# A change to a kernel

A Trainium2 kernel in raw Bass. Each change is traced through the code before it is run; then its result is given, and at the end why.

## The inputs

From the reference program:

~~~python
D_MODEL = 2048
BATCH = 1
SEQ = 256
DEPTH = 2
N_A_LAYERS = DEPTH // 2
N_B_LAYERS = DEPTH - N_A_LAYERS
POOL_WINDOWS = (2, 4, 8, 16)
N_POOL_GROUPS = len(POOL_WINDOWS)
POOL_GROUP_DIM = D_MODEL // N_POOL_GROUPS
HEAD_DIM = 128
N_HEADS = D_MODEL // HEAD_DIM
Q_BLOCK = 128
N_GROUPS = 4
EXPERTS_PER_GROUP = 4
N_EXPERTS = N_GROUPS * EXPERTS_PER_GROUP
TOP_K_IN_GROUP = 2
D_FF_EXPERT = D_MODEL // 4
EPS = 1e-6
kernel_name = "hybrid_pool_stickbreak_hmoe"
_drawn_inputs = setup_inputs
def setup_inputs(seed: int = 0) -> dict:
    key = jax.random.key(seed)
    ks = jax.random.split(key, 20)
    f32 = jnp.float32
    D, C, HD, F = D_MODEL, POOL_GROUP_DIM, HEAD_DIM, D_FF_EXPERT
    def nrm(k, shape, fan_in):
        return jax.random.normal(k, shape, f32) * fan_in ** -0.5
    def gain(k, shape):
        return 1.0 + 0.05 * jax.random.normal(k, shape, f32)
    return {
        "x": jax.random.normal(ks[0], (BATCH, SEQ, D), f32),
        "norm_mix": gain(ks[1], (DEPTH, D)),
        "norm_ffn": gain(ks[2], (DEPTH, D)),
        "pool_w": nrm(ks[3], (N_A_LAYERS, N_POOL_GROUPS, C, C), C),
        "pool_scale": gain(ks[4], (N_A_LAYERS, D)),
        "kv_norm": gain(ks[5], (D,)),
        "w_kv": nrm(ks[6], (D, 2 * D), D),
        "k_norm": gain(ks[7], (HD,)),
        "w_q": nrm(ks[8], (N_B_LAYERS, D, D), D),
        "q_norm": gain(ks[9], (N_B_LAYERS, HD)),
        "w_o": nrm(ks[10], (N_B_LAYERS, D, D), D),
        "moe_w_grp": nrm(ks[11], (DEPTH, D, N_GROUPS), D),
        "moe_b_grp": 0.01 * jax.random.normal(ks[12], (DEPTH, N_GROUPS), f32),
        "moe_w_rt": nrm(ks[13], (DEPTH, N_GROUPS, D, EXPERTS_PER_GROUP), D),
        "moe_b_rt": 0.01 * jax.random.normal(ks[14], (DEPTH, N_GROUPS, EXPERTS_PER_GROUP), f32),
        "moe_w_gate": nrm(ks[15], (DEPTH, N_EXPERTS, D, F), D),
        "moe_w_up": nrm(ks[16], (DEPTH, N_EXPERTS, D, F), D),
        "moe_w_down": nrm(ks[17], (DEPTH, N_EXPERTS, F, D), F),
    }
def setup_inputs(seed=0):
    import zlib
    import numpy as np
    out = dict(_drawn_inputs(seed))
    spreads = {}
    factors = {'k_norm': 3.891, 'q_norm': 3.918, 'moe_b_grp': 5.177, 'moe_b_rt': 4.401}
    for name, (base, spread) in spreads.items():
        noise = np.random.default_rng([zlib.crc32(name.encode()), seed]).standard_normal(out[name].shape)
        drawn = base * np.exp(spread * noise) if base else spread * noise
        out[name] = __import__('jax').numpy.asarray(drawn.astype(out[name].dtype))
    for name, factor in factors.items():
        out[name] = (out[name] * factor).astype(out[name].dtype)
    return out
~~~

## The kernel

This version passes the check below. Parts that the changes do not touch are left out, as marked.

~~~python
from contextlib import ExitStack
import numpy as np
import concourse.bass as bass
from concourse import mybir
F32 = mybir.dt.float32
BF16 = mybir.dt.bfloat16
I32 = mybir.dt.int32
ALU = mybir.AluOpType
ACT = mybir.ActivationFunctionType
AX_X = mybir.AxisListType.X
P = 128
SEQ = 256
D = 2048
NT = SEQ // P
KD = D // P
NG = 4
GD = D // NG
WINDOWS = (2, 4, 8, 16)
HD = 128
NH = D // HD
HG = NH // NG
EXP = 16
EPG = EXP // NG
FF = 512
KF = FF // P
CAP = 64
NPAIR = EXP // 2
NBLK = 4
BLK = D // NBLK
# ... lines 30 to 44 stand in the diff
PLACES = {m: place_of(m) for m in range(AHEAD)}
# ... lines 46 to 54 stand in the diff
BIG = 1e30
F32R = mybir.dt.float32r
ZC = SEQ + P
C_ID, C_TRI, C_IOTA = 0, 128, 256
C_TIE = C_IOTA + CAP
C_STACK = C_TIE + 16
C_EARLY = C_STACK + 20
C_NSUF, C_NONE, C_ADD = C_EARLY, C_EARLY + 128, C_EARLY + 256
C_END = C_ADD + ZC
REACH = 16
BAND = P + REACH + P
V_MIX, V_Q, V_KV, V_FFN, V_HEAD, V_END = 0, 16, 32, 48, 80, 82
def constant_table():
    c = np.zeros((P, C_END), np.float32)
    row, col = np.arange(P)[:, None], np.arange(P)[None, :]
    c[:, C_ID:C_ID + P] = row == col
    c[:, C_TRI:C_TRI + P] = row < col
    c[:, C_NSUF:C_NSUF + P] = -(row >= col).astype(np.float32)
    c[:, C_NONE:C_NONE + P] = -1.0
    seen = (row < col).astype(np.float32)
    c[:, C_ADD:C_ADD + ZC] = (np.concatenate([seen, np.ones((P, P), np.float32), seen], 1) - 1.0) * BIG
    c[:, C_IOTA:C_IOTA + CAP] = np.arange(1, CAP + 1)
    c[:, C_TIE:C_TIE + 16] = [-2.0 ** -126 if j < e else 0.0 for e in range(4) for j in range(4)]
    c[:, C_STACK:C_STACK + 20] = row % 32 == np.arange(20)
    return c
def band_table():
    src, dst = np.arange(SEQ)[:, None], np.arange(SEQ)[None, :]
    out = np.zeros((P, NG, BAND), np.float32)
    for g, w in enumerate(WINDOWS):
        m = ((src <= dst) & (src > dst - w)) / np.minimum(dst + 1, w) - (src == dst)
        out[:, g, :P + REACH], out[:, g, P + REACH:] = m[:P, :P + REACH], m[P:, P:]
    return out.reshape(P, NG * BAND)
def build(nc, x, norm_mix, norm_ffn, pool_w, pool_scale, kv_norm, w_kv, k_norm, w_q, q_norm, w_o,
          w_grp, b_grp, w_rt, b_rt, w_gate, w_up, w_down, table, bands, out):
    with ExitStack() as ctx:
# ... lines 90 to 93 left out
        ring = sb("ring", [P, SLOTS, 2048])
# ... lines 95 to 114 left out
        KB = 1024
        ARENA = -(-nc.sbuf_base // 32) * 32
        sb("arena", [P, 102 * KB // 4])
        def at(offset, name, shape, dt=F32):
            return nc.alloc_sbuf_tensor_at(name, shape, dt, offset=ARENA + offset)
        xs = at(0, "xs", [P, 2, KD, SEQ], F32R)
        ws = at(32 * KB, "ws", [P, UNIT_BUFS, 2, 2, BLK], F32R)
# ... lines 122 to 124 left out
        vec_rows = at(101 * KB, "vec_rows", [V_END, P])
        route_rows = at(74 * KB, "route_rows", [5 * KD, 2, 4 * P])
        gain_rows = at(78 * KB, "gain_rows", [4, 8 * P])
        bias_row = at(65 * KB, "bias_row", [1, 2, 20])
        one_row = at(101 * KB + 512, "one_row", [1, P])
        scale_src = at(82 * KB, "scale_src", [1, NG, 2 * BLK])
        scale_012 = at(66 * KB, "scale_012", [P, NG - 1, BLK])
        scale_3 = at(90 * KB, "scale_3", [P, BLK])
        scale_rows = [scale_012[:, 0, :], scale_012[:, 1, :], scale_012[:, 2, :], scale_3[:, :]]
        xr = at(56 * KB, "xr", [P, 8, SEQ])
        xr_all = at(56 * KB, "xr_all", [P, KD, SEQ])
        parts = at(72 * KB, "parts", [P, 3, NT, D], BF16)
        rest = at(96 * KB, "rest", [P, NT, BLK])
        junk = at(100 * KB, "junk", [P, BLK], BF16)
        oT = at(56 * KB, "oT", [P, NH, SEQ])
        kT = at(72 * KB, "kT", [P, HG, SEQ])
        qT = at(76 * KB, "qT", [P, HG, SEQ])
        vrow = at(80 * KB, "vrow", [P, NT, HG * HD])
        raw = at(84 * KB, "raw", [P, NT, HG, HD])
        lnk = at(88 * KB, "lnk", [P, HG, ZC])
        soft = at(94 * KB, "soft", [P, HG, ZC])
        att = soft
        squares = at(100 * KB, "squares", [P, HG, HD])
        junk_att = at(88 * KB, "junk_att", [P, D])
        y_hi = at(0, "y_hi", [P, NBLK, BLK], F32R)
        xg = at(8 * KB, "xg", [P, 2, KD, CAP])
        silu_g = at(16 * KB, "silu_g", [CAP, FF])
        hid = at(18 * KB, "hid", [CAP, FF])
# ... lines 153 to 159 stand in the diff
        gate_rest = at(26 * KB + 384, "gate_rest", [P, NT, EXP])
        gate_parts = at(26 * KB + 512, "gate_parts", [P, NT, EXP, 3], BF16)
        side = at(27 * KB, "side", [P, NT, 2, 6], BF16)
        y_lo3 = at(23 * KB, "y_lo3", [P, BLK], F32R)
        y_lo012 = at(96 * KB, "y_lo012", [P, 3, BLK], F32R)
        y_lo = [y_lo012[:, 0, :], y_lo012[:, 1, :], y_lo012[:, 2, :], y_lo3[:, :]]
        member = at(27 * KB + 512, "member", [P, NT, EXP], BF16)
        gate = at(27 * KB + 768, "gate", [P, NT, EXP])
        slot_of = at(28 * KB, "slot_of", [P, NT, EXP])
        over_gate = at(28 * KB + 256, "over_gate", [P, NT, EXP])
        route5 = at(28 * KB + 512, "route5", [P, 4, NT, 5, 4])
# ... lines 171 to 177 stand in the diff
        last_y_hi = at(56 * KB, "last_y_hi", [P, NBLK, BLK], F32R)
        last_y_lo = at(64 * KB, "last_y_lo", [P, NBLK, BLK], F32R)
        last_putT = at(98 * KB, "last_putT", [P, SEQ], F32R)
        ident = const[:, C_ID:C_ID + P]
        tri = const[:, C_TRI:C_TRI + P]
        iota = const[:, C_IOTA:C_IOTA + CAP]
        tie = const[:, C_TIE:C_TIE + 16].rearrange("p (e j) -> p e j", e=4)
        ps = ctx.enter_context(nc.psum_tensor("ps", [P, 8, 512], F32))
        lg_ps = ps[:, 4, 0:40].rearrange("p (t e) -> p t e", t=NT)
        ahead = ps[:, 4, 40:200].rearrange("p (r e j) -> p r e j", e=4, j=4)
        beaten = ps[:, 4, 200:360].rearrange("p (r e j) -> p r e j", e=4, j=4)
        place = ps[:, 4, 360:400].rearrange("p (t r e) -> p t r e", t=NT, r=5)
        FIRST_SCALES = ps[0:CAP, 5, 506:512]
        slot_loaded = [sem(f"slot_loaded{j}") for j in range(SLOTS)]
        extra_loaded = [sem(f"extra_loaded{j}") for j in range(EXTRA + EARLY)]
        slot_read = sem("slot_read")
        x_loaded = [sem(f"x_loaded{t}") for t in range(NT)]
        table_loaded = sem("table_loaded")
        band_loaded = sem("band_loaded")
        route_loaded = sem("route_loaded")
        late_loaded = sem("late_loaded")
        ssq_done = sem("ssq_done")
        ms_done = sem("ms_done")
        pool_step = sem("pool_step")
        rs_done = sem("rs_done")
        band_done = sem("band_done")
        vec_turned = sem("vec_turned")
        vec_done = sem("vec_done")
        ones_done = sem("ones_done")
        turned = sem("turned")
# ... lines 208 to 213 left out
        unit_used = sem("unit_used")
# ... lines 215 to 224 left out
        mid_done = [sem(f"mid_done{t}") for t in range(NT)]
        lo_done = [sem(f"lo_done{t}") for t in range(NT)]
        route_mm = sem("route_mm")
# ... lines 228 to 245 left out
        over = [{n: sem(f"over{l}_{n}") for n in
                 ("rows", "xr", "loaded", "gu", "silu", "hid", "turned", "hidT", "down", "added")}
# ... lines 248 to 280 left out
        def slot(n):
            return ring[:, n % SLOTS, :]
# ... lines 283 to 288 left out
        for m in range(NPAIR * PAIR_SLOTS):
            if m < AHEAD and PLACES[m][0] != "ring":
                kind, j = PLACES[m]
                EXTRA_OF[m] = (EXTRA + j if kind == "early" else j, use_of(m))
# ... lines 293 to 300 left out
            if n < START_ATT:
                return slot_read, expert_loads_read(0, n)
            if n < START_O:
                return unit_lo, UNIT_ATT + 2 * (n - START_ATT) + 2
            if n < START_MOE[1]:
                return unit_lo, UNIT_O + 2 * (n - START_O) + 2
            return slot_read, expert_loads_read(1, n)
        WIDE_FROM = 4
        seconds = [START_MOE[l] + RING_OF[SLOTS * e + m] for l in range(2) for e in range(2 * WIDE_FROM, EXP - 2)
                   for m in range(1, SLOTS, 2)]
        signals, count_of = [0] * SLOTS, {}
        for n in range(START_MOE[1] + MOE_SLOTS):
            if n not in seconds:
                signals[n % SLOTS] += 16
            count_of[n] = signals[n % SLOTS]
        def slot_in(eng, n, i=0, per=0):
            eng.wait_ge(slot_loaded[n % SLOTS], count_of[n] + i * (16 * per // SLOTS))
        w_gate_v = w_gate.rearrange("l e (h p j) f -> l e h p j f", h=2, p=P)
        w_up_v = w_up.rearrange("l e (h p j) f -> l e h p j f", h=2, p=P)
        w_down_v = w_down.rearrange("l e (h p j) d -> l e h p j d", h=2, p=P)
        w_down_cols = w_down.rearrange("l e (k p) (c d) -> l e c p k d", p=P, c=NBLK)
        def block_of(w, l, e, q):
            return w[l, e, q // 2][:, 4 * (q % 2):4 * (q % 2) + 4, :]
        w_kv_v = w_kv.rearrange("(k p) (b c) -> b p k c", p=P, c=BLK)
        w_q_v = w_q[0].rearrange("(k p) (b c) -> b p k c", p=P, c=BLK)
        w_o_v = w_o[0].rearrange("(k p) (b c) -> b p k c", p=P, c=BLK)
        pool_w_v = pool_w[0].rearrange("g (k p) c -> g p k c", p=P)
        WARM_START, WARM_BANDS, WARM_ROUTE, WARM_PICK, WARM_UNITS = 56, 16, 16, 6, 4
# ... lines 329 to 335 stand in the diff
            return max(u for u in range(LAST_UNITS[l]) if u % UNIT_BUFS == b) + 1
        MIX_BANKS = (4, 2)
        PUT_BANKS = ((4, 5), (2, 3), (4, 5), (6, 7))
        X_BANKS = (2, 3, 0, 1, 2, 3, 6, 7)
        LAST_DOWN = (16, 20)
        HALF = BLK // 2
        LAST = EXP - 1
        def last_y_ps(c, h):
            return ps[CAP * h:CAP * h + CAP, 1, 0:HALF] if c % 2 == 0 else ps[CAP * h:CAP * h + CAP, 0, HALF:2 * HALF]
        def in_tiles(s, t, c):
            half = parts[:, s, t, c // 2 * 1024:(c // 2 + 1) * 1024].rearrange("q (j p) -> q j p", j=8)
            return half[:, :, 64 * (c % 2):64 * (c % 2) + 64]
        def rest_tiles(t):
            return rest[:, t].rearrange("q (j p) -> q j p", j=8)
        def resid_tiles(t, c):
            return resid[:, t, c * BLK:(c + 1) * BLK].rearrange("q (p j) -> q j p", j=8)
        def resid_top(t, c):
            return resid[:, t, c * BLK:(c + 1) * BLK].bitcast(BF16).rearrange("q (p j h) -> q j p h", j=8, h=2)[:, :, :, 1]
        def rest_top(t):
            return rest[:, t].bitcast(BF16).rearrange("q (j p h) -> q j p h", j=8, h=2)[:, :, :, 1]
        block = ctx.enter_context(nc.Block())
        @block.sync
        def _(sp):
            def load(n, src, dst=None, i=0, per=0):
                if n >= SLOTS:
                    before, value = when_read(n - SLOTS)
                    sp.wait_ge(before, value + i * per * (2 if before is unit_lo else 1))
                sp.dma_start(four(n) if dst is None else dst, src).then_inc(slot_loaded[n % SLOTS], 16)
            def expert_load(l, e, m):
                if m < 8:
                    return block_of((w_gate_v, w_up_v)[m % 2], l, e, m // 2)
                return w_down_v[l, e, (m - 8) // 2][:, m % 2, :]
            def two_slots(n, e, l, m):
                both = ring[:, n % SLOTS:n % SLOTS + 2, :]
                if m < 8:
                    both, src = both.rearrange("p a (j f) -> p (a j) f", j=4), (w_gate_v, w_up_v)[m // 2 % 2][l, e, m // 4]
                else:
                    src = w_down_v[l, e, (m - 8) // 2]
                sp.dma_start(both, src).then_inc(slot_loaded[n % SLOTS], 16)
            def ring_view(n, m):
                return four(n) if m < 8 else slot(n)
            def moe(l):
                n0 = START_MOE[l]
                for m in ISSUE_ORDER[l] + list(range(FIRST, AHEAD)):
# ... lines 380 to 385 stand in the diff
                            sp.wait_ge(unit_used, last_use(l, (1, 2, 0)[j]))
                        elif j == WS_EXTRA:
                            sp.wait_ge(route_mm, 4 * l + 1)
                        elif j >= EXTRA:
                            sp.wait_ge(unit_used, XS_HALF_READ[l])
                        elif l:
                            sp.wait_ge(xs_lo, 16 + 3)
                        else:
                            sp.wait_ge(resid_added, 8)
                        row = EXTRA_BUFS[j]
                        sp.dma_start(row.rearrange("p (k c) -> p k c", k=4) if part < 8 else row,
                                     expert_load(l, e, part)).then_inc(extra_loaded[j], 16)
                    else:
                        n = n0 + RING_OF[m]
                        load(n, expert_load(l, e, part), ring_view(n, part))
                n1 = n0 + RING_OF[AHEAD]
                def free(e, m):
                    sp.wait_ge(slot_read, SLOTS * (EXP * l + e - 1) + m + 1)
                def one_slot(n, e, m):
                    free(e, m)
                    sp.dma_start(ring_view(n, m), expert_load(l, e, m)).then_inc(slot_loaded[n % SLOTS], 16)
                for m in range(SLOTS):
                    n = n1 + m
                    load(n, expert_load(l, 2 * PEELED, m), ring_view(n, m))
                with sp.Fori(2 * PEELED + 1, 2 * WIDE_FROM) as e:
                    for m in range(SLOTS):
                        one_slot(n1 + m, e, m)
                with sp.Fori(2 * WIDE_FROM, LAST - 1) as e:
                    for m in range(0, SLOTS, 2):
# ... lines 415 to 417 left out
                for p in range(PAIR_SLOTS):
                    n = n2 + p
                    free(LAST - 1, p)
                    if p < LAST_DOWN[0]:
                        sp.dma_start(four(n), expert_load(l, LAST - 1 + p // 8, p % 8)).then_inc(slot_loaded[n % SLOTS], 16)
                    elif p < LAST_DOWN[1]:
                        sp.dma_start(slot(n), expert_load(l, LAST - 1, p - 8)).then_inc(slot_loaded[n % SLOTS], 16)
# ... lines 425 to 427 left out
                count = sp.value_load(flags[0:1, l:l + 1], min_val=0, max_val=SEQ)
                with sp.If(count > CAP):
# ... lines 430 to 436 left out
                    with sp.Fori(1, EXP) as e:
                        sp.wait_ge(over[l]["down"], NT * e)
                        again(e)
                    sp.wait_ge(over[l]["down"], NT * EXP)
# ... lines 441 to 449 left out
            sp.dma_start(scale_src[:, :, 0:BLK], pool_scale.rearrange("a (g c) -> a g c", g=NG)).then_inc(scale_loaded, 16)
# ... lines 451 to 461 left out
            def group(g, n, i):
                for kind, src in enumerate((w_kv_v[g], w_q_v[g], w_kv_v[g + NG])):
                    for q in range(4):
                        load(n + 4 * kind + q, src[:, 4 * q:4 * q + 4, :], None, i, SLOTS)
# ... lines 466 to 473 left out
            for m in range(8):
# ... lines 475 to 479 left out
                sp.dma_start(out[0, t * P:(t + 1) * P, c * BLK:(c + 1) * BLK],
                             resid[:, t, c * BLK:(c + 1) * BLK]).then_inc(stored, 16)
            sp.wait_ge(stored, 16 * 8)
        @block.gpsimd
        def _(pool):
# ... lines 485 to 487 left out
            def left(l, c):
                if l + c:
                    pool.wait_ge(lo_done[1], NBLK * l + c)
                    pool.wait_ge(mid_done[1], NBLK * l + c)
# ... lines 492 to 494 left out
            def third(l, c, t):
                pool.wait_ge(rest_done[t], NBLK * l + c + 1)
                nc.gpsimd.tensor_tensor(in_tiles(2, t, c), rest_tiles(t), rest_top(t),
                                        ALU.subtract).then_inc(lo_done[t], 1)
# ... lines 499 to 509 left out
            for g in range(NG):
                if g == NG - 1:
                    pool.wait_ge(scale_spread, g)
                nc.gpsimd.partition_broadcast(scale_rows[g], scale_src[0:1, g, 0:BLK]).then_inc(scale_spread, 1)
# ... lines 514 to 531 left out
        def _(act):
# ... lines 533 to 535 left out
            def unit(u, n, h, gain=None, used=True, i=0, per_u=0, per_n=0):
# ... lines 537 to 540 left out
                if gain is None:
# ... lines 542 to 547 left out
            def square(l, c, t):
# ... lines 549 to 551 left out
                nc.scalar.activation(junk[:, :], resid[:, t, c * BLK:(c + 1) * BLK], ACT.Square,
# ... lines 553 to 566 left out
            def logits_out(l):
                act.wait_ge(route_mm, 4 * l + 1)
                nc.scalar.activation(logitsT[:, :], ps[:, 6, 0:SEQ], ACT.Copy).then_inc(hidT_done, 1)
            def second(l, c, t):
                act.wait_ge(rest_done[t], NBLK * l + c + 1)
                nc.scalar.activation(in_tiles(1, t, c), rest_top(t), ACT.Copy).then_inc(mid_done[t], 1)
            def moe(l, between=None):
# ... lines 574 to 579 left out
                def expert_in(i, b):
# ... lines 581 to 585 left out
                    nc.scalar.activation(hidT[:, b], ps[:, 1 - b, 0:KF * CAP].rearrange("p (k s) -> p k s", k=KF),
# ... lines 587 to 591 left out
                def pair(i):
                    for b in range(2):
                        expert_in(i, b)
                        if b == 0:
                            nc.scalar.activation(putT[:, :], ps[:, 1, SEQ:2 * SEQ], ACT.Copy).then_inc(putT_done, 1)
# ... lines 597 to 601 left out
                def last_pairs(between=None):
                    pair(NPAIR - 2)
                    for b in range(2):
# ... lines 605 to 609 left out
                        nc.scalar.activation(hidT[:, b], ps[:, 0, 0:KF * CAP].rearrange("p (k s) -> p k s", k=KF),
                                             ACT.Copy).then_inc(hidT_done, 1)
                        if b == 0:
                            nc.scalar.activation(last_putT[:, :], ps[:, 0, SEQ:2 * SEQ], ACT.Copy).then_inc(putT_done, 1)
# ... lines 614 to 623 left out
                    if between is not None:
                        between()
                    act.wait_ge(mix_done, 8 * NPAIR * (l + 1) - 1)
                    nc.scalar.activation(resid[:, 0, 3 * BLK:], ps[:, PUT_BANKS[3][0], :], ACT.Copy).then_inc(row0_added, 1)
                act.wait_ge(route_dve, 3 * (l + 1))
                count = act.value_load(flags[0:1, l:l + 1], min_val=0, max_val=SEQ)
                with act.If(count > CAP):
                    last_pairs()
                    with act.Fori(0, EXP) as e:
                        for t in range(NT):
# ... lines 634 to 637 left out
                            nc.scalar.activation(o_hidT[:, :, :], ps[:, 2, :].rearrange("p (k s) -> p k s", k=KF),
                                                 ACT.Copy).then_inc(over[l]["hidT"], 1)
                    act.wait_ge(over[l]["added"], 4 * NT * EXP)
                    if between is not None:
# ... lines 642 to 653 left out
            def pooled_hi(b):
                act.wait_ge(turned, b + 1)
                for k in range(2):
                    last = nc.scalar.activation(xs[:, 0, 2 * b + k, :], ps[:, BAND_BANKS[b], k * SEQ:(k + 1) * SEQ], ACT.Copy,
# ... lines 658 to 842 left out
        def _(dve):
# ... lines 844 to 850 left out
            def unit(u, n, h, gain=None, i=0, per_u=0):
                dve.wait_ge(unit_hi, u + 1 + i * per_u)
                b = u % UNIT_BUFS
                src = four(n)[:, 2 * h:2 * h + 2, :]
                if gain is None:
                    nc.vector.tensor_tensor(ws[:, b, 1], src, ws[:, b, 0].bitcast(F32), ALU.subtract).then_inc(unit_lo, 1)
                else:
                    for k in range(2):
                        last = nc.vector.scalar_tensor_tensor(
                            out=ws[:, b, 1, k, :], in0=src[:, k, :], scalar=vecs[:, gain + k:gain + k + 1],
                            in1=ws[:, b, 0, k, :].bitcast(F32), op0=ALU.mult, op1=ALU.subtract)
                    last.then_inc(unit_lo, 1)
            def left(l, c, t):
                if l + c:
                    dve.wait_ge(lo_done[t], NBLK * l + c)
                    dve.wait_ge(mid_done[t], NBLK * l + c)
# ... lines 867 to 869 left out
            def third(l, c):
                dve.wait_ge(rest_done[0], NBLK * l + c + 1)
                nc.vector.tensor_tensor(in_tiles(2, 0, c), rest_tiles(0), rest_top(0),
                                        ALU.subtract).then_inc(lo_done[0], 1)
# ... lines 874 to 882 left out
            def moe(l, between=None):
# ... lines 884 to 886 left out
                dve.wait_ge(route_mm, 4 * l + 2)
# ... lines 888 to 913 left out
                dve.wait_ge(route_mm, 4 * l + 3)
# ... lines 915 to 987 left out
                dve.wait_ge(route_mm, 4 * l + 4)
# ... lines 989 to 992 left out
                def add_rows(i):
                    for m in range(8):
                        c, t = m // 2, m % 2
                        dve.wait_ge(mix_done, 8 * NPAIR * l + 8 * i + m + 1)
                        rb = resid[:, t, c * BLK:(c + 1) * BLK]
                        nc.vector.tensor_tensor(rb, rb, ps[:, 4 + t, :], ALU.add).then_inc(resid_added, 1)
                def pair(i, before=None):
                    if before is not None:
# ... lines 1001 to 1017 left out
                def last_pairs(between=None):
# ... lines 1019 to 1035 left out
                    def last_y(c):
                        for h in range(2):
                            cols = slice(h * HALF, (h + 1) * HALF)
                            dve.wait_ge(y_hi_done, NBLK * ((EXP + 1) * l + LAST) + 2 * c + h + 1)
                            nc.vector.tensor_tensor(last_y_lo[CAP:2 * CAP, c, cols], last_y_ps(c, h),
                                                    last_y_hi[CAP:2 * CAP, c, cols].bitcast(F32),
                                                    ALU.subtract).then_inc(y_lo_done, 1)
                    def last_add(c, t):
                        dve.wait_ge(mix_done, 8 * NPAIR * l + 8 * i + 2 * c + t + 1)
                        rb = resid[:, t, c * BLK:(c + 1) * BLK]
# ... lines 1046 to 1056 left out
                    if between is not None:
# ... lines 1058 to 1061 left out
                most_count = dve.value_load(flags[0:1, l:l + 1], min_val=0, max_val=SEQ)
                with dve.Fori(1, NPAIR - 2) as i:
                    pair(i, i - 1)
                with dve.If(most_count > CAP):
# ... lines 1066 to 1075 left out
                    with dve.Fori(0, EXP) as e:
                        for t in range(NT):
# ... lines 1078 to 1081 left out
                            dve.wait_ge(over[l]["down"], NT * e + t + 1)
                            for c in range(NBLK):
                                rb = resid[:, t, c * BLK:(c + 1) * BLK]
# ... lines 1085 to 1088 left out
                    if between is not None:
# ... lines 1090 to 1101 left out
            def pooled_lo(b):
                dve.wait_ge(xs_hi, b + 1)
                for k in range(2):
                    last = nc.vector.scalar_tensor_tensor(
                        out=xs[:, 1, 2 * b + k, :], in0=ps[:, BAND_BANKS[b], k * SEQ:(k + 1) * SEQ],
# ... lines 1107 to 1120 left out
            def mixed_in(g, t):
# ... lines 1122 to 1128 left out
                rb = resid[:, t, g * BLK:(g + 1) * BLK]
# ... lines 1130 to 1303 left out
            for c in range(NBLK):
# ... lines 1305 to 1307 left out
                for t in range(NT):
# ... lines 1309 to 1312 left out
                    rb = resid[:, t, c * BLK:(c + 1) * BLK]
# ... lines 1314 to 1330 left out
        def _(pe):
            mm = nc.tensor.matmul
            def unit(u, tiles, first, last_unit, free=None, i=0, per_u=0, bank=4):
                pe.wait_ge(unit_lo, u + 1 + i * per_u)
                b = u % UNIT_BUFS
                for t in range(NT):
                    if first and free is not None:
                        free(t)
                    for j, k in enumerate(tiles):
                        cols = slice(t * P, (t + 1) * P)
                        for n, (px, pw) in enumerate(((0, 0), (0, 1), (1, 0))):
                            last = mm(ps[:, bank + t, :], xs[:, px, k, cols], ws[:, b, pw, j, :],
# ... lines 1343 to 1346 left out
            def turn_block(l, c, tiles=(0, 1)):
# ... lines 1348 to 1356 left out
                for j in range(4):
                    k = 4 * c + j
                    for t in tiles:
                        col = (j % 2) * SEQ + t * P
# ... lines 1361 to 1364 left out
            def route_block(l, c):
# ... lines 1366 to 1368 left out
                for j in range(4):
# ... lines 1370 to 1373 left out
                    last = mm(ps[32 * j:32 * j + 32, 6, 0:SEQ], w_route[:, col:col + 32], xr[:, 4 * (c % 2) + j, :],
                              start=(c == 0), stop=(c == NBLK - 1))
                if c == NBLK - 1:
                    last.then_inc(route_mm, 1)
            def keep_clock(n, bank=3):
                for _ in range(n):
                    for c in (0, P):
                        mm(ps[:, bank, c:c + P], counters[:, 1, :], counters[:, 1, :], start=True, stop=True)
            def moe(l, between=None):
# ... lines 1383 to 1386 left out
                for t in range(NT):
                    last = mm(ps[:, 7, 32 * t:32 * t + 20], logitsT[:, t * P:(t + 1) * P],
                              const[:, C_STACK:C_STACK + 20], start=True, stop=True)
                last.then_inc(route_mm, 1)
# ... lines 1391 to 1393 left out
                mm(ps[:, 7, 64:80], before, member[:, 0, :], start=True, stop=True)
                mm(ps[:, 7, 80:96], every, member[:, 0, :], start=True, stop=False)
                mm(ps[:, 7, 80:96], before, member[:, 1, :], start=False, stop=True).then_inc(route_mm, 1)
                mm(ps[:, 5, 0:EXP], every, member[:, 0, :], start=True, stop=False)
                mm(ps[:, 5, 0:EXP], every, member[:, 1, :], start=False, stop=True).then_inc(route_mm, 1)
                keep_clock(WARM_PICK)
                def gather_scales(e, rows=None):
                    for t in range(NT):
                        last = mm(ps[0:CAP, e, 506:512] if rows is None else rows, pick[:, t, e, :], side[:, t, e, :], start=(t == 0),
                                  stop=(t == NT - 1))
                    last.then_inc(scales_gathered, 1)
                def gather(e, tiles):
                    for k in tiles:
                        for s in range(3):
                            for t in range(NT):
                                last = mm(ps[:, 6 + k // 8, (k % 8) * CAP:(k % 8 + 1) * CAP],
                                          parts[:, s, t, k * P:(k + 1) * P], pick[:, t, e, :],
                                          start=(s == 0 and t == 0), stop=(s == 2 and t == NT - 1))
                        if k % 8 == 7:
                            last.then_inc(gathered, 1)
                def gather_quarter(q):
                    bank, at = 6 + q % 2, (q // 2) * 4 * CAP
                    for j in range(4):
                        k = 4 * q + j
                        for s in range(3):
                            for t in range(NT):
                                last = mm(ps[:, bank, at + j * CAP:at + (j + 1) * CAP],
                                          parts[:, s, t, k * P:(k + 1) * P], pick[:, t, 0, :],
                                          start=(s == 0 and t == 0), stop=(s == 2 and t == NT - 1))
                    last.then_inc(gathered if q % 2 else quarter_gathered, 1)
                PICKS = NPAIR * l
                XG = EXP * l
                pe.wait_ge(hi_done, 8 * (l + 1))
                for t in range(NT):
                    pe.wait_ge(mid_done[t], NBLK * (l + 1))
                    pe.wait_ge(lo_done[t], NBLK * (l + 1))
                pe.wait_ge(pick_done, PICKS + 1)
                gather_quarter(0)
                gather_quarter(1)
                def wide(i):
                    return isinstance(i, int) and WIDE_FROM <= i < NPAIR - 1
                def loaded(i, b, m, loop=None):
                    if isinstance(i, int) and i < PEELED:
# ... lines 1437 to 1443 stand in the diff
                    else:
                        first = i if loop is None else loop
                        n = n0 + RING_OF[AHEAD] + PAIR_SLOTS * (first - PEELED) + SLOTS * b + m
                        if n not in seconds:
                            if loop is None:
                                slot_in(pe, n)
                            else:
                                slot_in(pe, n, i - loop, PAIR_SLOTS)
                    return slot(n)
                def gate_up(i, b, q, loop):
                    if wide(i if loop is None else loop):
                        at = (4 * (q // 2) + q % 2, 4 * (q // 2) + 2 + q % 2)
                    else:
                        at = (2 * q, 2 * q + 1)
                    return [loaded(i, b, m, loop).rearrange("p (k c) -> p k c", k=4) for m in at]
                def blocks_read(i, q, loop):
                    return 4 * (q % 2) if wide(i if loop is None else loop) else 2
                def down_rows(rows, k):
                    return rows[:, :].rearrange("s (h p j) -> s h j p", h=2, j=2)[:, k // 2, k % 2, :]
                def put_rows(i, m):
                    c, t = m // 2, m % 2
                    if t == 0:
                        pe.wait_ge(y_lo_done, NBLK * ((EXP + 1) * l + 2 * i + 1) + c + 1)
                    pe.wait_ge(resid_added, add0 + 8 * i + m - 1)
                    mm(ps[:, 4 + t, :], putT[:, t * P:(t + 1) * P], y_hi[:, c, :], start=True, stop=False)
                    mm(ps[:, 4 + t, :], putT[:, t * P:(t + 1) * P], y_lo[c], start=False, stop=True).then_inc(mix_done, 1)
                def put_last(c):
                    done = NBLK * ((EXP + 1) * l + LAST) + 2 * c + 2
# ... lines 1472 to 1475 left out
                    for t in range(NT):
                        mm(ps[:, banks[t], :], last_putT[:, t * P:(t + 1) * P], last_y_hi[:, c, :],
                           start=not (c == 3 and t == 0), stop=False)
                        mm(ps[:, banks[t], :], last_putT[:, t * P:(t + 1) * P], last_y_lo[:, c, :], start=False,
                           stop=True).then_inc(mix_done, 1)
                def pair(i, before=None, loop=None):
                    for b in range(2):
                        quarters = b == 0 and before is None
# ... lines 1484 to 1488 left out
                        for q in range(4):
# ... lines 1490 to 1494 left out
                            for j in range(4):
                                k = 4 * q + j
                                for h in range(2):
                                    last = mm(ps[CAP * h:CAP * h + CAP, b, :], xg[:, b, k, :], both[h][:, j, :],
# ... lines 1499 to 1501 left out
                            if b == 0 and before is not None:
                                put_rows(before, 2 * q)
                                put_rows(before, 2 * q + 1)
                            if quarters and q == 1:
                                gather_quarter(2)
                                gather_quarter(3)
                            if b == 0 and before is None and q == 2:
                                pe.wait_ge(side_done, PICKS + 1)
                                gather_scales(0, FIRST_SCALES)
                        if b == 1:
                            pe.wait_ge(pick_done, PICKS + i + 2)
                            pe.wait_ge(side_done, PICKS + i + 2)
                        gather_scales(1 - b)
                        gather(1 - b, range(TURN_AT))
                        pe.wait_ge(slot_scale_done, XG + 2 * i + b + 2)
                        pe.wait_ge(hid_done, EXP * l + 2 * i + b + 1)
                        if b == 0:
                            for t in range(NT):
                                mm(ps[:, 1, SEQ + t * P:SEQ + (t + 1) * P], pick[:, t].rearrange("p e s -> p (e s)"),
                                   ident_b[:, :], start=True, stop=True)
                        else:
                            gather(0, range(TURN_AT, TURN_AT + 1))
                        for k in range(KF):
                            last = nc.tensor.transpose(ps[:, 1 - b, k * CAP:(k + 1) * CAP], down_rows(hid, k),
                                                       const[0:CAP, C_ID:C_ID + CAP])
                        last.then_inc(hid_turned, 1)
                        gather(1 - b, range(TURN_AT + b, KD))
                        pe.wait_ge(hidT_done, (EXP + 1) * l + 2 * i + b + 2)
                        if b == 1:
                            pe.wait_ge(y_lo_done, NBLK * ((EXP + 1) * l + 2 * i + 1))
                        for k in range(KF):
# ... lines 1533 to 1540 stand in the diff
                    def gate_up_block(b, q):
                        both = [loaded(i, 0, 8 * b + 2 * q + h).rearrange("p (k c) -> p k c", k=4) for h in range(2)]
                        for j in range(4):
                            k = 4 * q + j
                            for h in range(2):
                                last = mm(ps[CAP * h:CAP * h + CAP, b, :], xg[:, b, k, :], both[h][:, j, :],
                                          start=(k == 0), stop=(k == KD - 1))
                        last.then_inc(slot_read, 2)
                    def hidden_turned(b):
                        pe.wait_ge(hid_done, EXP * l + LAST + b)
                        for t in range(0 if b else NT):
                            mm(ps[:, 0, SEQ + t * P:SEQ + (t + 1) * P], pick[:, t].rearrange("p e s -> p (e s)"),
                               ident_b[:, :], start=True, stop=True)
                        for k in range(KF):
                            rows = down_rows(hid, k) if b == 0 else hid[:, k * P:(k + 1) * P]
                            last = nc.tensor.transpose(ps[:, 0, k * CAP:(k + 1) * CAP], rows, const[0:CAP, C_ID:C_ID + CAP])
                        last.then_inc(hid_turned, 1)
                    pe.wait_ge(xg_done, 2 * (XG + LAST - 1) + 1)
                    pe.wait_ge(hidT_done, (EXP + 1) * l + LAST)
                    for q in range(4):
                        if q == 2:
                            pe.wait_ge(xg_done, 2 * (XG + LAST - 1) + 2)
                        gate_up_block(0, q)
                        put_rows(i - 1, 2 * q)
                        put_rows(i - 1, 2 * q + 1)
                    gather_scales(1)
                    gather(1, range(KD))
                    hidden_turned(0)
                    pe.wait_ge(slot_scale_done, XG + LAST + 1)
                    for q in range(4):
# ... lines 1571 to 1573 left out
                        if q == 2:
                            pe.wait_ge(resid_added, add0 + 8 * (NPAIR - 1))
                            mm(ps[:, PUT_BANKS[3][0], :], ident, resid[:, 0, 3 * BLK:], start=True, stop=False)
                    pe.wait_ge(hidT_done, (EXP + 1) * l + LAST + 1)
                    for k in range(KF):
                        down = loaded(i, 0, LAST_DOWN[0] + k)
                        for c in range(NBLK):
                            h = c % 2
                            last = mm(ps[CAP * h:CAP * h + CAP, 2 + c // 2, :], hidT[:, 0, k, :],
                                      down[:, c * BLK:(c + 1) * BLK], start=(k == 0), stop=(k == KF - 1))
# ... lines 1584 to 1588 left out
                    for c in range(NBLK):
                        down = loaded(i, 0, LAST_DOWN[1] + c).rearrange("p (k c) -> p k c", k=KF)
                        if c >= 2:
                            pe.wait_ge(y_lo_done, NBLK * ((EXP + 1) * l + LAST) + 2 * (c - 1))
                        for k in range(KF):
                            for h in range(2):
                                last = mm(last_y_ps(c, h), hidT[:, 1, k, :], down[:, k, h * HALF:(h + 1) * HALF],
                                          start=(k == 0), stop=(k == KF - 1))
# ... lines 1597 to 1599 left out
                    if between is not None:
# ... lines 1601 to 1604 left out
                count = pe.value_load(flags[0:1, l:l + 1], min_val=0, max_val=SEQ)
# ... lines 1606 to 1614 left out
                def overflow():
# ... lines 1616 to 1619 left out
                    for t in range(NT):
                        for k in range(KD):
                            for part in range(3):
                                last = mm(ps[:, 4 * t + k // 4, (k % 4) * P:(k % 4 + 1) * P],
                                          parts[:, part, t, k * P:(k + 1) * P], ident_b[:, :], start=(part == 0),
                                          stop=(part == 2))
# ... lines 1626 to 1628 left out
                    with pe.Fori(0, EXP) as e:
                        pe.wait_ge(o["loaded"], 16 * SLOTS * e + 16 * SLOTS)
                        for t in range(NT):
                            for h in range(2):
                                for k in range(KD):
                                    last = mm(ps[:, h, :], xr_all[:, k, t * P:(t + 1) * P], four(2 * (k // 4) + h)[:, k % 4, :],
# ... lines 1635 to 1637 left out
                            for k in range(KF):
                                last = nc.tensor.transpose(ps[:, 2, k * P:(k + 1) * P], down_rows(o_hid, k), ident)
                            last.then_inc(o["turned"], 1)
                            pe.wait_ge(o["hidT"], NT * e + t + 1)
                            for c in range(NBLK):
                                for k in range(KF):
                                    last = mm(ps[:, 4 + c, :], o_hidT[:, k, :], slot(8 + k)[:, c * BLK:(c + 1) * BLK],
                                              start=(k == 0), stop=(k == KF - 1))
                            last.then_inc(o["down"], 1)
                            pe.wait_ge(o["added"], 4 * NT * e + 4 * t + 4)
                    if between is not None:
# ... lines 1649 to 1659 left out
            def bands_in(b):
                pe.wait_ge(band_done, b // 2 + 1)
                bank = BAND_BANKS[b]
                for k in (2 * b, 2 * b + 1):
                    c = (k % 2) * SEQ
                    mm(ps[:, bank, c:c + P + REACH], resid[:, 0, k * P:(k + 1) * P], band_s[:, b // 2, 0:P + REACH],
                       start=True, stop=False, skip_group_check=True)
                    last = mm(ps[:, bank, c + P:c + SEQ], resid[:, 1, k * P:(k + 1) * P], band_s[:, b // 2, P + REACH:BAND],
                              start=False, stop=True, skip_group_check=True)
                last.then_inc(turned, 1)
            def route_weights():
# ... lines 1671 to 1678 left out
                mm(ps[:, 7, 320:360], one_row[:, :], bias_row[:, :, :].rearrange("a l e -> a (l e)"),
# ... lines 1680 to 1715 left out
            def turn_pair(b):
# ... lines 1717 to 1721 left out
                for k in (2 * b, 2 * b + 1):
                    for t in range(NT):
                        c = (k % 2) * SEQ + t * P
# ... lines 1725 to 1742 left out
            def scores(g):
                pe.wait_ge(heads_out, 4 * g + 4)
                for h in range(HG):
                    mm(ps[:, h, 0:SEQ], kT[:, h, 0:P], qT[:, h, :], start=True, stop=False, skip_group_check=True)
                    last = mm(ps[:, h, SEQ:ZC], kT[:, h, P:SEQ], qT[:, h, P:SEQ], start=False, stop=True,
                              skip_group_check=True)
                last.then_inc(z_done, 1)
            def suffix_sums(g):
                pe.wait_ge(late_loaded, 16)
                pe.wait_ge(soft_done, 2 * g + 2)
                for h in range(HG):
                    mm(ps[:, h, 0:ZC], const[:, C_NSUF:C_NSUF + P], soft[:, h, :], start=False, stop=False,
                       skip_group_check=True)
                    last = mm(ps[:, h, P:SEQ], const[:, C_NONE:C_NONE + P], soft[:, h, SEQ:ZC], start=False, stop=True,
                              skip_group_check=True)
                last.then_inc(cum_done, 1)
            def mix_values(g):
                pe.wait_ge(att_done, g + 1)
                for h in range(HG):
                    c = (h % 2) * SEQ
                    mm(ps[:, 6 + h // 2, c:c + SEQ], vrow[:, 0, h * P:(h + 1) * P], att[:, h, 0:SEQ], start=True,
                       stop=False)
                    last = mm(ps[:, 6 + h // 2, c + P:c + SEQ], vrow[:, 1, h * P:(h + 1) * P], att[:, h, SEQ:ZC],
# ... lines 1766 to 1836 left out
def kernel(**inputs):
# ... lines 1838 to 1846 left out
    out = nc.dram_tensor("out_rows", (1, SEQ, D), F32, kind="ExternalOutput").ap()
# ... lines 1848 to 1850 left out
~~~

## The check

Each version is built for the chip and then run in the instruction-level simulator with its race detector on. The run must end, and the outputs must be finite and agree with the reference within bounds. A version can fail by a data race, a semaphore race, a deadlock, NaN or inf, wrong values, a read of memory that it has not written, or a refusal by the build. The simulator fills memory that was never written with NaN and refuses most reads of bytes that still belong to an earlier tile. The race detector takes semaphore waits and drains, with what follows from them, as order. Queue order serves between TensorE's matmuls and transposes, except in the row-tile case below; on another engine it does not order a compute instruction's write after an earlier compute instruction's read, whatever the distance. It also counts as data races, when nothing orders them, two engines on one PSUM bank and 32-partition quadrant, reads included; two matmuls from different row tiles of one tiling mode into one bank and quadrant; and two Pool instructions in which different Q7 cores both read or both write the same 16 partitions, the cores being counted from each operand's start partition. A wait on an engine's compute instruction covers its earlier compute instructions. Most reads of SBUF or PSUM bytes last written under another tensor's name are refused, padding included.

## Change 1, to the kernel above

~~~diff
--- before.py
+++ after.py
@@ -30,15 +30,18 @@
 SLOTS = 12
 PAIR_SLOTS = 2 * SLOTS
 EXTRA = 5
-EARLY = 2
+EARLY = 3
 WIDE = SLOTS + EXTRA
 PEELED = 3
 AHEAD = PEELED * PAIR_SLOTS
 FIRST = WIDE + EARLY
-EARLY_LOADS = (11, 7)
+EARLY_LOADS = (11, 7, 10)
 ROUND = [m for m in range(FIRST) if m not in EARLY_LOADS]
 BEFORE = {m: m - WIDE if m - FIRST >= WIDE else ROUND[m - FIRST] for m in range(FIRST, AHEAD)}
+BACK_TO_RING = AHEAD - 2
 def place_of(m):
+    if m == BACK_TO_RING:
+        return "ring", None
     while m in BEFORE:
         m = BEFORE[m]
     return ("early", EARLY_LOADS.index(m)) if m in EARLY_LOADS else ("ring", None) if m < SLOTS + EARLY else ("extra", m - SLOTS - EARLY)
@@ -46,9 +49,9 @@
 EXTRA_USES = [sum(1 for m in range(AHEAD) if PLACES[m] == ("extra", j)) for j in range(EXTRA)] + [1] * EARLY
 def use_of(m):
     return 1 + use_of(BEFORE[m]) if m in BEFORE else 0
-OLD_XR = 18
-ISSUE_ORDER = [[0, 1, 2, 3, 4, 5, 6, 8, 9, 10, 12, 7, 11, 13, 14, 15, 16, 17, OLD_XR],
-               [OLD_XR, 0, 1, 2, 3, 4, 5, 6, 8, 9, 10, 12, 7, 11, 13, 14, 15, 16, 17]]
+OLD_XR = 19
+ISSUE_ORDER = [[0, 1, 2, 3, 4, 5, 6, 8, 9, 12, 13, 7, 11, 14, 15, 16, 17, 18, OLD_XR, 10],
+               [OLD_XR, 0, 1, 2, 3, 4, 5, 6, 8, 9, 12, 13, 7, 11, 14, 15, 16, 17, 18, 10]]
 MOE_SLOTS = NPAIR * PAIR_SLOTS - sum(EXTRA_USES)
 UNIT_BUFS = 3
 EPS = 1e-6
@@ -153,7 +156,7 @@
         hidT = at(20 * KB, "hidT", [P, 2, KF, CAP])
         pick = at(31 * KB, "pick", [P, NT, 2, CAP], BF16)
         logitsT = at(24 * KB, "logitsT", [P, SEQ])
-        putT = at(25 * KB, "putT", [P, SEQ], F32R)
+        putT = at(22 * KB, "putT", [P, SEQ], F32R)
         lg = at(26 * KB, "lg", [P, NT, 20])
         group_hot = at(26 * KB + 160, "group_hot", [P, NT, 4])
         gate_rs = at(26 * KB + 256, "gate_rs", [P, NT, EXP])
@@ -171,7 +174,9 @@
         route4 = at(29 * KB + 512, "route4", [P, 3, NT, 4])
         route1 = at(30 * KB, "route1", [P, 8, NT, 5])
         extra = at(32 * KB, "extra", [P, EXTRA, 2048])
-        early = [at(16 * KB * j, f"early{j}", [P, 2048]) for j in range(EARLY)]
+        early = [at(16 * KB * j, f"early{j}", [P, 2048]) for j in range(EARLY - 1)]
+        split_012 = at(96 * KB, "split_012", [P, 3 * BLK])
+        split_3 = at(24 * KB, "split_3", [P, BLK])
         o_silu = at(8 * KB, "o_silu", [P, FF])
         o_hid = at(10 * KB, "o_hid", [P, FF])
         o_hidT = at(12 * KB, "o_hidT", [P, KF, P])
@@ -329,7 +334,8 @@
         BAND_BANKS = (0, 1, 2, 3, 0, 1, 6, 7)
         TURN_AT = 11
         WS_EXTRA = 3
-        EXTRA_BUFS = [extra[:, j, :] for j in (1, 2, 0, 3, 4)] + [early[j][:, :] for j in range(EARLY)]
+        EXTRA_BUFS = [extra[:, j, :] for j in (1, 2, 0, 3, 4)] + [early[j][:, :] for j in range(EARLY - 1)] + [None]
+        SPLIT = EXTRA + EARLY - 1
         LAST_UNITS = (UNIT_ATT, UNIT_O + 8 * NBLK)
         XS_HALF_READ = (4, UNIT_O + 8 * (NBLK - 1) + 4)
         def last_use(l, b):
@@ -380,6 +386,15 @@
                     e, part = m // SLOTS, m % SLOTS
                     if m in EXTRA_OF:
                         j, use = EXTRA_OF[m]
+                        if j == SPLIT:
+                            for t in range(NT):
+                                sp.wait_ge(mid_done[t], NBLK * (l + 1))
+                                sp.wait_ge(lo_done[t], NBLK * (l + 1))
+                            sp.wait_ge(route_mm, 4 * l + 4)
+                            src = expert_load(l, e, part)
+                            sp.dma_start(split_012[:, :], src[:, 0:3 * BLK]).then_inc(extra_loaded[j], 16)
+                            sp.dma_start(split_3[:, :], src[:, 3 * BLK:]).then_inc(extra_loaded[j], 16)
+                            continue
                         if use:
                             sp.wait_ge(slot_read, NPAIR * PAIR_SLOTS * l + BEFORE[m] + 1)
                         elif j < WS_EXTRA:
@@ -1437,7 +1452,7 @@
                         nth = PAIR_SLOTS * i + SLOTS * b + m
                         if nth in EXTRA_OF:
                             j, use = EXTRA_OF[nth]
-                            pe.wait_ge(extra_loaded[j], 16 * (EXTRA_USES[j] * l + use + 1))
+                            pe.wait_ge(extra_loaded[j], (32 if j == SPLIT else 16) * (EXTRA_USES[j] * l + use + 1))
                             return EXTRA_BUFS[j]
                         n = n0 + RING_OF[nth]
                         slot_in(pe, n)
@@ -1533,8 +1548,9 @@
                             down = loaded(i, b, 8 + k, loop)
                             for c in range(NBLK):
                                 h = c % 2
-                                last = mm(ps[CAP * h:CAP * h + CAP, 2 + c // 2, :], hidT[:, b, k, :],
-                                          down[:, c * BLK:(c + 1) * BLK], start=(k == 0), stop=(k == KF - 1))
+                                cols = down[:, c * BLK:(c + 1) * BLK] if down is not None else \
+                                    split_012[:, c * BLK:(c + 1) * BLK] if c < 3 else split_3[:, :]
+                                last = mm(ps[CAP * h:CAP * h + CAP, 2 + c // 2, :], hidT[:, b, k, :], cols, start=(k == 0), stop=(k == KF - 1))
                             last.then_inc(slot_read, 1)
                 def last_pair(between):
                     i = NPAIR - 1
~~~

### Trace

1. The hunks in order.
- Hunk 1: `EARLY` 2→3, `EARLY_LOADS` gains 10, `FIRST` becomes 20, and load 70 (`BACK_TO_RING`) is forced into the ring.
- Hunk 2: `OLD_XR` 19 and new issue orders, with load 10 last.
- Hunk 3: `putT` moves from 25 KB to 22 KB.
- Hunk 4: `early` keeps two buffers. `split_012` (96 KB, 6 KB) and `split_3` (24 KB, 2 KB) are new.
- Hunk 5: `EXTRA_BUFS` ends in None, and `SPLIT` = 5+3-1 = 7.
- Hunk 6: SP loads index 10 by two DMAs after waits on `mid_done`, `lo_done` and `route_mm`.
- Hunk 7: PE waits for 32 per use on `extra_loaded[7]`.
- Hunk 8: the down matmuls choose `split_012`/`split_3` when `down` is None.

2. Placement arithmetic. Loads 0..14 less 7, 10, 11 give twelve ring loads: 0-6, 8, 9, 12, 13, 14. Loads 15..19 are extras 0..4. `ROUND` has 20-3 = 17 entries, equal to `WIDE`, so `BEFORE` for m=20..36 is `ROUND[0..16]`, and m=37 gives 20. Ring: 20-31, 37-48, 54-65. Extras: 32-36, 49-53, 66-69. Load 70 would be position (70-20)%17 = 16, extra 4, but goes to the ring; 71 is position 0, ring. Ring total: 12·4+2 = 50. Extra uses: 4,4,4,4,3, plus three early = 22, and 50+22 = 72.

3. Does the ring after AHEAD shift? Before: `FIRST`=19, extras 4 each = 20, plus 2 = 22, so `MOE_SLOTS` = 192-22 = 170. After: 192-22 = 170. `RING_OF[AHEAD]` stays at offset 50 if it numbers ring loads in order (its assigning lines are left out), so the even alignment used by `two_slots` and the `seconds` list do not move. That explains `BACK_TO_RING`.

4. Is load 70 handled consistently? `EXTRA_OF` takes only `PLACES[m][0] != "ring"`, so SP uses `load(n, ...)` and PE uses `slot_in(pe, n)`. With n offset 48, the previous holder is offset 36, m=54, already consumed in program order before 70. `load` waits through `when_read(n - SLOTS)`, which goes by n and not by `BEFORE`. The body of `expert_loads_read` is left out. No later load inside AHEAD has 70 as its `BEFORE` (70+17 = 87). Extra 4 holds 19, 36, 53, uses 0, 1, 2, with `EXTRA_USES[4]` = 3; layer 1 waits 16·(3+use+1) = 64, 80, 96, matching three increments per layer. This closes.

5. Issue order. Both lists hold 20 distinct indices 0..19. Ring loads appear ascending: 0-6, 8, 9, 12, 13, then 14 after 7 and 11, in the old pattern. 19 is extra 4, so the `resid_added`/`xs_lo` branch still meets `OLD_XR`; 15-17 take the `unit_used` branch and 18 takes `route_mm 4*l+1`.

6. Could load 10's waits deadlock? They need `mid_done[t]`, `lo_done[t]` at 4(l+1) and `route_mm` at 4l+4. PE reaches the fourth `route_mm` increment before any expert matmul. PE also waits on all `mid_done` and `lo_done` before `gather_quarter(0)`, so these counts arrive without expert data. Loads behind it start at m=20, whose slot is freed only by pair 0's reads. PE blocks at k=2 of expert 0 until load 10 lands, and loads 8, 9, 11 are already issued. No cycle.

7. Semaphore of the split load. `extra_loaded` has 5+3 = 8 members, index 7 exists, and `EXTRA_USES[7]` = 1. Waits: 32 and 64. Two DMAs in flight share one semaphore, against which the Trainium skill's DMA page warns, because an intermediate count says nothing. Here the wait is the full sum of both, so neither can be missing. Layer 1's increments follow SP's wait on `route_mm` 8, which PE gives after its layer 0 wait for 32. No ambiguous meeting.

8. Shapes. Part 10 is `w_down_v[l, 0, 1][:, 0, :]`, [128, 2048]. Columns 0:1536 go to `split_012` [128, 1536] and the remaining 512 to `split_3`. On PE, c=0,1,2 slice `split_012` in 512s and c=3 takes all of `split_3`. `hidT` and both buffers are F32, like the ring. `down` is None only for load 10, a down part; the `gate_up` rearrange never sees it. Output banks and start/stop are unchanged.

9. `split_012`, bytes 96-102 KB, against `rest` (96-100). Its readers are `second` (gives `mid_done`) and `third` on Pool or DVE (gives `lo_done`); SP waits for all four counts, and the writes of `rest` precede these reads through `rest_done`. Closed.

10. Against `junk` (100-101 KB): written by ACT's Square, with no direct wait by SP. Does anything order it? The squares feed the row norm, which scales the logits that decide `member`; PE multiplies `member[:, 0, :]` and `member[:, 1, :]` before the fourth increment. Both tiles' squares therefore precede `route_mm` 4l+4. The printed lines leave out the individual waits, but the data dependence requires them. `vec_rows` and `one_row` have earlier PE readers. `soft`/`att` (94-100), `squares` and layer 0's `last_putT` (98-99) end before layer 1's routing.

11. Later owner `y_lo012`, the same 6 KB. DVE writes it from the y banks, which are complete only after k=3; PE's k=2 read is earlier in the same accumulation. The subtraction needs finished sums and `y_hi`, so the order holds. Rows 0-63 and 64-127 are rewritten under the name `y_lo012` by experts 0 and 1 before pair 1's `put_rows`. No stale name is read.

12. `split_3`, 24-26 KB. Prior owner `logitsT` (24-25) is written by ACT and read by PE before `route_mm` 4l+2; SP waits 4l+4. `xs` bytes there (second half, k=8,9) were read by PE units earlier. `lg` starts at 26 KB. `y_lo3` spans 23-25 KB and overlaps 24-25, but it is written after expert 0's down matmuls, as in step 11. The old `putT` at 25-26 would have been written by ACT in pair 0 before the down reads of b=0, which explains its move.

13. New `putT`, 22-23 KB. `hidT` is 2·4·64·4 = 2 KB at 20-22; `y_lo3` starts at 23. `early1` spans 16-24, so there is a new overlap: load 7, read by PE at pair 0, b=0, q=3. ACT writes `putT` after `hidT[:, 0]` has been copied out of transposes that PE issues after that gate/up, so the read is done. Layer 1's load of `early1` waits on `unit_used` from layer 1's projections, long after `put_rows(i - 1, ...)` of layer 0 read `putT`. DVE's `xs[:, 1, 6]` writes over these bytes follow layer 0's residual adds, which wait on `mix_done` from those matmuls.

14. First trip in pair 0: k=0,1 come from the ring, k=2 from the split, k=3 from `early0` (load 11, 0-8 KB); `y_hi` overwrites `early0` only afterwards, as in step 11. A middle trip (pair 2, b=1, k=2) reads load 70 from ring slot offset 48. The last pair uses ring slots only, and its buffers are untouched. SBUF does not grow, as both new names lie inside the 102 KB arena; there is one more semaphore, whose total cannot be formed.

15. Weighing. No printed line gives a fault. The riskiest access is the DMA into `split_012` over `rest` and `junk`, closed by the `lo_done`/`mid_done` waits and by `sp.wait_ge(route_mm, 4 * l + 4)`. Residual doubt lies in the omitted ring numbering and norm waits. The forecast is a pass.

Verdict before the run: it passes the check (chance of passing: 88 in 100).

### Result

The version passed the check.

## Why change 1 passed

A near version failed with a data race:

~~~text
RaceCondition: Single-core race (core 0)
WRITE(xs_49) without proper synchronization with prior op WRITE(early1_101) that updates extra_loaded6 to 16, but this WRITE only waited on extra_loaded6 >= 0. The prior op is SDMA packets on HWDGE queue of SP (qSPDynamicHW) engines 0,1,2,3,4,5,6,7,8,9,10,11,12,13,14,15 (#28 on engine 0).
Prior Instruction I-145 :  SP DMACopy wait:S[unit_used]>=4 out=[dt.float32@early1_101_set:[[2048, 128], [1, 2048]]] in=[dt.float32@in_moe_w_up_set+526336:[[4096, 128], [1, 2048]]] queue=qSPDynamicHW mode=Copy oob_is_err=True cce_op=AluOpType.bypass single_packet=False ant_dge_precooked=True  update:S[extra_loaded6]+=16
[cut]
~~~

From that version to this one:

~~~diff
--- before.py
+++ after.py
@@ -157,5 +157,5 @@
         pick = at(31 * KB, "pick", [P, NT, 2, CAP], BF16)
         logitsT = at(24 * KB, "logitsT", [P, SEQ])
-        putT = at(25 * KB, "putT", [P, SEQ], F32R)
+        putT = at(22 * KB, "putT", [P, SEQ], F32R)
         lg = at(26 * KB, "lg", [P, NT, 20])
         group_hot = at(26 * KB + 160, "group_hot", [P, NT, 4])
@@ -175,7 +175,7 @@
         route1 = at(30 * KB, "route1", [P, 8, NT, 5])
         extra = at(32 * KB, "extra", [P, EXTRA, 2048])
-        early = [at(12 * KB * j, f"early{j}", [P, 2048]) for j in range(EARLY - 1)]
+        early = [at(16 * KB * j, f"early{j}", [P, 2048]) for j in range(EARLY - 1)]
         split_012 = at(96 * KB, "split_012", [P, 3 * BLK])
-        split_3 = at(22 * KB, "split_3", [P, BLK])
+        split_3 = at(24 * KB, "split_3", [P, BLK])
         o_silu = at(8 * KB, "o_silu", [P, FF])
         o_hid = at(10 * KB, "o_hid", [P, FF])
@@ -391,4 +391,5 @@
                                 sp.wait_ge(mid_done[t], NBLK * (l + 1))
                                 sp.wait_ge(lo_done[t], NBLK * (l + 1))
+                            sp.wait_ge(route_mm, 4 * l + 4)
                             src = expert_load(l, e, part)
                             sp.dma_start(split_012[:, :], src[:, 0:3 * BLK]).then_inc(extra_loaded[j], 16)
~~~

The packing of bytes 0–32 KB could most easily have broken. `xs` holds its high parts at 0–16 KB and its low parts at 16–32 KB, 1 KB per tile. Layer 0's `early` loads wait only for `XS_HALF_READ[0]` = 4. Units consume two tiles each, so this likely means tiles 0–7 are read while tiles 8–15 may still be unwritten.

The line that keeps it right is `at(16 * KB * j, ...)`: `early0` covers high tiles 0–7 and `early1`, at 16–24 KB, low tiles 0–7.

The near version used `12 * KB * j`, so `early1` spanned 12–20 KB and took in high tiles 12–15. Its load is the printed DMA with `wait:S[unit_used]>=4`, on `extra_loaded6`. The later `WRITE(xs_49)` waited on `extra_loaded6 >= 0`, so nothing ordered it after the load. It is likely `pooled_hi` for block 6 or 7. The rule, from the stated check and the message, is that two writes to the same bytes, the earlier one by an SP DMA as here, need a wait.

With `early1` back at 16–24 KB, `split_3` moves to 24 KB, clear of it. `putT` moves to 22 KB, clear of `split_3` but inside the bytes of `early1`; it is written only after load 7 has been read there, as step 13 says. `split_012` and `split_3` are ordered by the `mid_done`, `lo_done` and `route_mm` waits. What dropping the `route_mm` wait alone would do is not run.

The trace in hindsight. The forecast was right. Steps 9 to 13 carried it by taking each new byte range against earlier and later owners. The recounts of 50 ring loads, 22 extra uses, load 70 after load 54, and waits of 32 and 64 all hold. The gap is coverage: step 13 places `early1` at 16–24 KB but checks its load only in layer 1, and does not test the layer 0 wait of 4 against `xs` tiles still to be written, the place where the near version raced. Steps 3, 4 and 10 rested partly on left-out lines (`RING_OF`, `expert_loads_read`, the norm waits). The pass settles those doubts for the checker, not for a chip.

To carry over. When prefetch buffers are repacked over an operand that is filled and consumed tile by tile, map each buffer to tile indices and check that its gate covers the last read of every tile beneath it and that no write to those tiles is still to come.
